# A change to a kernel

A Trainium2 kernel in raw Bass. Each change is traced through the code before it is run; then its result is given, and at the end why.

## The inputs

From the reference program:

~~~python
D_MODEL = 1024
BATCH = 1
SEQ = 256
DEPTH = 2
DEC_BATCH = 1
DEC_SEQ = 64
PAST_LEN = 512
CHUNK = 64
EPS = 1e-6
NEG_INF = -1e30
POOL_WINDOWS = (2, 4, 8, 16)
POOL_GROUPS = 4
POOL_GROUP_DIM = D_MODEL // 8
POOL_WIDTH = POOL_GROUPS * POOL_GROUP_DIM
POOL_HIST = 16 - 1
SWA_HEADS = 8
SWA_KV_HEADS = 2
SWA_HEAD_DIM = 64
SWA_GROUP = SWA_HEADS // SWA_KV_HEADS
SWA_WIDTH = SWA_HEADS * SWA_HEAD_DIM
SWA_KV_WIDTH = SWA_KV_HEADS * SWA_HEAD_DIM
WINDOW = 128
WINDOW_CHUNKS = WINDOW // CHUNK
BAND = WINDOW + CHUNK
NUM_BUCKETS = 32
MAX_DISTANCE = 128
MLA_HEADS = 8
MLA_NOPE_DIM = 64
MLA_ROPE_DIM = 32
MLA_QK_DIM = MLA_NOPE_DIM + MLA_ROPE_DIM
MLA_V_DIM = 64
MLA_Q_LORA = 384
MLA_KV_LORA = 256
MLA_WIDTH = MLA_HEADS * MLA_V_DIM
ROPE_THETA = 10000.0
Q_BLOCK = 128
N_BRANCH = 3
D_FF = -(-8 * D_MODEL // (3 * 256)) * 256
OFF_SWA_Q = POOL_WIDTH
OFF_SWA_K = OFF_SWA_Q + SWA_WIDTH
OFF_SWA_V = OFF_SWA_K + SWA_KV_WIDTH
OFF_MLA_Q = OFF_SWA_V + SWA_KV_WIDTH
~~~

The reference program's inputs, by name, type and shape:

~~~text
x_prompt: float32 [1, 256, 1024]
x_sample: float32 [1, 64, 1024]
cache_mla_latent: float32 [2, 1, 512, 256]
cache_mla_krope: float32 [2, 1, 512, 32]
cache_swa_k: float32 [2, 1, 128, 2, 64]
cache_swa_v: float32 [2, 1, 128, 2, 64]
state_pool: float32 [2, 1, 15, 512]
rel_bias: float32 [32, 8]
norm_mix: float32 [2, 1024]
w_in: float32 [2, 1024, 5024]
pool_w: float32 [2, 4, 128, 128]
pool_scale: float32 [2, 512]
swa_q_norm: float32 [2, 64]
swa_k_norm: float32 [2, 64]
swa_sink: float32 [2, 8]
mla_q_norm: float32 [2, 384]
mla_w_qup: float32 [2, 384, 768]
mla_kv_norm: float32 [2, 256]
mla_w_kvup: float32 [2, 256, 1024]
mla_qk_q_norm: float32 [2, 96]
mla_qk_k_norm: float32 [2, 96]
w_branch_pool: float32 [2, 512, 1024]
w_branch_swa: float32 [2, 512, 1024]
w_branch_mla: float32 [2, 512, 1024]
w_out: float32 [2, 1024, 1024]
norm_ffn: float32 [2, 1024]
w_gate_up: float32 [2, 1024, 5632]
w_down: float32 [2, 2816, 1024]
~~~

## The kernel

This version passes the check below. Parts that the changes do not touch are left out, as marked.

~~~python
import math
from contextlib import ExitStack
import concourse.bass as bass
import numpy as np
from concourse import mybir
F32 = mybir.dt.float32
F32R = mybir.dt.float32r
ALU = mybir.AluOpType
ACT = mybir.ActivationFunctionType
AX = mybir.AxisListType
ds = bass.ds
DEPTH, D, SEQ, DEC, PAST = 2, 1024, 256, 64, 512
T = SEQ + DEC
# ... lines 14 to 17 left out
CHUNK, WINDOW, BAND = 64, 128, 192
MH, QK, NOPE, ROPE = 8, 96, 64, 32
ROWS = NOPE + 2 * ROPE
# ... lines 21 to 24 left out
POOLS = (2, 4, 8, 16)
# ... lines 26 to 37 left out
NT = 131
QT = 6
ITEMS, SW_ITEMS = 9, 5
# ... lines 41 to 51 left out
def item_tile(i):
    return T_ATT + (4 + 3 * i if i < SW_ITEMS else BR_GATES + SW_ITEMS + 6 * (i - SW_ITEMS) + 5)
N_KV, N_Q, N_SWK, NNORM = 0, 1, 2, 3
NSTAT = NNORM + 2
C_MIX, C_FFN, C_PS, C_SWQ, C_SWK, C_MQ, C_MKV, C_GQ, C_GK, C_SINK, NPAR = 0, 8, 16, 20, 21, 22, 25, 27, 28, 29, 33
S_COR, S_EPS, S_OWN, NCS = 384, 448, 450, 452
K_ONES, K_BLK, K_ID, K_TAB, K_COR, K_EPS, K_ROW, K_NEG, NCST = 0, 128, 256, 384, 704, 768, 770, 898, 962
TABLE = ((0, 0, 64, 32), (0, 32, 64, 32), (0, 96, 64, 32), (1, 32, 96, 32),
# ... lines 60 to 72 left out
SWA = [(0, 64, 0, 0, None), (0, 128, 0, 0, None), (0, 192, 0, 1, 0), (64, 192, 1, 2, 1), (256, 192, 3, 4, 2)]
class Signals:
    def __init__(self, sem):
# ... lines 76 to 98 left out
        self.tile_full = sem("tile_full")
# ... lines 100 to 130 left out
        self.sq_mq = sem("sq_mq")
        self.mq_stat = sem("mq_stat")
# ... lines 133 to 147 left out
        self.own_parts = sem("own_parts")
        self.own_ready = sem("own_ready")
        self.kn_zero = sem("kn_zero")
        self.q_plain = sem("q_plain")
        self.q_sine = sem("q_sine")
        self.q_pair = sem("q_pair")
# ... lines 154 to 159 stand in the diff
        self.p_norm = sem("p_norm")
        self.pt_full = sem("pt_full")
        self.pt_copied = sem("pt_copied")
        self.pt_copied_act = sem("pt_copied_act")
        self.yp_high = sem("yp_high")
        self.ya_high = sem("ya_high")
# ... lines 166 to 184 left out
def trunk(nc, w_all, x_in, par_in, cst_in, rb_in, oh_in, lat_in, kr_in, swk_in, swv_in, hist_in,
          y_out, lat_out, kr_out, k_out, v_out, pool_out, scratch):
    base = [(nc.sbuf_base + 63) // 64 * 64]
    def at(name, shape, dt, offset):
        return nc.alloc_sbuf_tensor_at(name, shape, dt, offset=offset)
# ... lines 190 to 223 left out
    Kt = sb("Kt", [ROWS, MH, NKEY])
    V = sb("V", [128, 7, 512])
    rQ = base[0]
    Q = sb("Q", [ROWS, MH, T])
    rz = base[0]
# ... lines 229 to 231 left out
    base[0] = rz + 10240
    Kn = at("Kn", [128, 2, MH, ROWS], F32, rz)
    sqn = at("sqn", [128, 2, 512], F32, rz + 2 * MH * ROWS * 4)
    Vs = sb("Vs", [128, 5, 128])
    kT = sb("kT", [128, 448])
    qsr = at("qsr", [128, 4, T], F32, rQ)
    kvr = at("kvr", [128, 2, T], F32, rQ)
# ... lines 239 to 244 stand in the diff
    msum = at("msum", [128, 2, T], F32, r1 + (2 * KC + 2) * T * 4)
    gm = at("gm", [128, 2, T], F32, r1 + (2 * KC + 4) * T * 4)
    actH = at("actH", [128, FC, T], F32R, r1)
    actL = at("actL", [128, FC, T], F32R, r1 + FC * T * 4)
    r2 = base[0]
    G = sb("G", [128, 16, T])
    yAH = sb("yAH", [128, 8, T], F32R)
    yAL = sb("yAL", [128, 8, T], F32R)
    Ps = sb("Ps", [128, 4, BAND])
    PTs = sb("PTs", [128, 512])
    o = r2
# ... lines 256 to 276 left out
    o += NKEY * 4
    stdk = at("stdk", [128, 2, T], F32, o + 2 * KP * 4)
    sqm = at("sqm", [128, 4, T], F32, o)
    krn = at("krn", [128, KB, ROPE], F32, o)
    krs = at("krs", [128, KB, ROPE], F32, o + KB * ROPE * 4)
    ssq = at("ssq", [128, KB, MH], F32, o + 2 * KB * ROPE * 4)
    rk = at("rk", [128, KB, MH], F32, o + 2 * KB * ROPE * 4 + KB * MH * 4)
# ... lines 284 to 289 stand in the diff
    fab = at("fab", [128, 2, T], F32, r2 + 6 * T * 4)
    fp = at("fp", [128, 2, T], F32, r2 + 8 * T * 4)
    rb = at("rb", [32, 8], F32, rQ + 7 * T * 4)
    onehot = at("onehot", [32, 256], F32, rQ + 7 * T * 4 + 64)
    psum = nc.alloc_psum_tensor("psum", [128, 8, 512], F32)
    s = Signals(nc.alloc_semaphore)
    raw_ready = [nc.alloc_semaphore(f"raw_ready{i}") for i in range(RING)]
# ... lines 297 to 306 left out
    def col(c, l, rows=slice(0, 128), n=1):
        return par[rows, ds(l * NPAR + c, n)]
    ones = cst[:, K_ONES:K_ONES + 128]
    blk = cst[:, K_BLK:K_BLK + 128]
    ident = cst[:, K_ID:K_ID + 128]
    own = cst[:, S_OWN:S_OWN + 2]
# ... lines 313 to 378 left out
    def _(sp):
# ... lines 380 to 398 left out
        for i in range(1, EARLY):
            for q in range(RING):
# ... lines 401 to 405 left out
                if 4 <= n < 12:
                    table, row, at_row, rows = TABLE[n - 4]
                    sp.dma_start((cos, sin)[table][row:row + rows, :],
                                 cst_in[at_row:at_row + rows, K_TAB:K_TAB + T]).then_inc(s.tab_in, 16)
# ... lines 410 to 442 left out
    def _(pe):
        mm = nc.tensor.matmul
# ... lines 445 to 514 left out
        def rope_columns(l):
# ... lines 516 to 520 left out
            last.then_inc(s.tile_full, 1)
        def key_rows(l, kb):
# ... lines 523 to 529 left out
            elif kb == CACHED:
                pe.wait_ge(s.tile_free, l * NT + T_QL + 2)
# ... lines 532 to 545 left out
        def value_rows(l, kb):
# ... lines 547 to 551 left out
            elif kb == CACHED:
                pe.wait_ge(s.tile_free, l * NT + T_QL + 3)
# ... lines 554 to 565 left out
        def turn_keys(l, kb):
            pe.wait_ge(s.kn_rope, l * KB + kb + 1)
            pe.wait_ge(s.kn_ready, l * KB + kb + 1)
            for h in range(MH):
# ... lines 570 to 574 left out
                rows = fresh(kb)
# ... lines 576 to 579 left out
        def scores(l, i, part=0):
# ... lines 581 to 586 left out
            if i == SW_ITEMS and part == 0:
                pe.wait_ge(s.tile_free, l * NT + T_Q + MH)
                pe.wait_ge(s.q_pair, 4 * l + 4)
            if i < 5:
                k0, nk, _, _, _ = SWA[i]
                for tp in range(2):
                    for h in range(2):
                        for kv in range(2):
                            rows, half = slice(kv * 64, kv * 64 + 64), slice(h * 64, h * 64 + 64)
                            last = mm(psum[half, kv, tp * BAND:tp * BAND + nk], qw[rows, tp, i, half],
                                      kT[rows, k0:k0 + nk], start=True, stop=True)
                last.then_inc(s.s_full, 1)
                return
            def sample():
                for j in range(2):
                    for hq in range(2):
                        h = 2 * (i - 5) + hq
                        last = mm(psum[hq * 64:hq * 64 + 64, 2 + j, 0:SK], Q[:, h, SEQ:T],
                                  Kt[:, h, SEQ + j * SK:SEQ + (j + 1) * SK], start=True, stop=True)
                return last
            def prompt():
                for b, (bank, c0, _) in enumerate(PCHUNK):
                    nk = (b + 1) * CHUNK
                    for hq in range(2):
                        h = 2 * (i - 5) + hq
                        last = mm(psum[hq * 64:hq * 64 + 64, bank, c0:c0 + nk], Q[:, h, b * CHUNK:b * CHUNK + CHUNK],
                                  Kt[:, h, 0:nk], start=True, stop=True)
                return last
            if i == SW_ITEMS:
# ... lines 616 to 623 left out
        def turn(l, i):
            if i == 0:
                pe.wait_ge(s.mq_root, l + 1)
            pe.wait_ge(s.p_norm, l * ITEMS + i + 1)
            tr = nc.tensor.transpose
            if i < 5:
                second = SWA[i][4]
                for t in range(4):
                    k0 = 64 if second is not None and t % 2 else 0
                    last = tr(psum[:, 2, t * 128:t * 128 + 128], Ps[:, t, k0:k0 + 128], ident)
                if second is not None:
                    flat = Ps[:].rearrange("p t k -> p (t k)")
                    for kv in range(2):
                        c = 2 * kv * BAND + 128
                        last = tr(psum[:, 3, kv * 128:kv * 128 + 128], flat[:, c:c + 128], ident)
            else:
                for b, c0 in enumerate(TURNED):
                    tr(psum[:, b // 3, b % 3 * 128:b % 3 * 128 + 128], Pm[:, c0:c0 + 128], ident)
                for kk in range(4):
                    last = tr(psum[:, 2, kk * 128:kk * 128 + 128], Pm[:, 128 + kk * 128:256 + kk * 128], ident)
            last.then_inc(s.pt_full, 1)
# ... lines 645 to 651 stand in the diff
            if i == SW_ITEMS - 1:
                pe.wait_ge(s.tile_free, l * NT + t - 2)
            if i < 5:
# ... lines 655 to 684 stand in the diff
                    mm(psum[rows[hq], b, 128:256], V[:, 1, cols[hq]], pt[:, 4:6, rows[hq]], start=False, stop=True)
                for kk in range(5):
                    for hq in range(2):
                        c = 768 + kk * 128 + hq * 64
                        p = PTm[:, c:c + 64] if kk < 4 else pt[:, 0, rows[hq]]
                        last = mm(psum[rows[hq], b, SEQ:T], V[:, (3, 4, 5, 6, 2)[kk], cols[hq]], p,
                                  start=kk == 0, stop=kk == 4)
            last.then_inc(s.tile_full, 1)
        def gate(l, g):
            if g == BR_GATES:
                pe.wait_ge(s.tile_free, l * NT + item_tile(SW_ITEMS - 1) + 1)
            dense(l, gate_unit(g), gate_tile(g))
        def branch(l, u, t, yh, yl, k0):
            pe.wait_ge(s.split_ready, l * NU + u + 1)
            for m2 in range(2):
                open_tile(l, t + m2)
                for k in range(4):
                    last = products(psum[:, tbank(t + m2), 0:T], u % RING, (4 * m2 + k) * 128, 128,
                                    yh[:, k0 + k, :], yl[:, k0 + k, :], k == 0, k == 3)
                last.then_inc(s.tile_full, 1)
        def ffn_pair(l, j, q0):
            for q in (q0, q0 + 1):
                t = T_FFN + q
                pe.wait_ge(s.tile_free, l * NT + j * 4 + (t - 3))
# ... lines 709 to 713 left out
                last.then_inc(s.tile_full, 1)
        pe.wait_ge(s.warm_zero, 1)
        for _ in range(WARM):
            mm(psum[:, tbank(3), 0:T], ssum[:, 0:128], ssum[:], start=True, stop=True)
        for l in range(DEPTH):
# ... lines 719 to 725 left out
            if l == 0:
                pe.wait_ge(s.rb_in, 32)
                mm(psum[0:8, 3, 256:512], rb[:], onehot[:], start=True, stop=True).then_inc(s.brel_mm, 1)
# ... lines 729 to 755 left out
            pe.wait_ge(s.tile_free, l * NT + T_SV + 1)
            pe.wait_ge(s.cache_v, 16 * l + 16)
            for half in range(2):
                t = T_TV + half
                open_tile(l, t)
                for e, c0 in enumerate((VBLK[0:3], VBLK[3:5])[half]):
                    last = nc.tensor.transpose(psum[:, tbank(t), e * 128:e * 128 + 128], vT[:, c0:c0 + 128], ident)
                last.then_inc(s.tile_full, 1)
            pe.wait_ge(s.std_ready, l * NSTAT + NSTAT - 1)
            for tp in range(2):
                pe.wait_ge(s.sq_swq, 4 * l + 2 * tp + 2)
                for i in range(SW_ITEMS):
                    c = 32 + 4 * i + tp
                    for h in range(2):
                        half = slice(h * 64, h * 64 + 64)
                        last = mm(psum[half, 3, c:c + 3:2], sqw[:, tp, i, half], blk[:, 0:65:64], start=True, stop=True)
                last.then_inc(s.swq_stat, 1)
            pe.wait_ge(s.split_ready, l * NU + U_PW + 1)
            for g in range(4):
# ... lines 775 to 777 left out
                products(psum[:, tbank(t), 0:T], U_PW % RING, g * 128, 128, dH[:, g, :], dL[:, g, :], True, True) \
                    .then_inc(s.tile_full, 1)
            pe.wait_ge(s.cq_ready, 3 * l + 3)
            for q in range(QT):
                t = T_Q + q
                open_tile(l, t)
                pe.wait_ge(s.split_ready, l * NU + U_QUP + q // 2 + 1)
                for c in range(3):
                    e = 8 * (q // 2) + 3 * (q % 2) + c
                    last = products(psum[:, tbank(t), 0:T], (U_QUP + e // 8) % RING, (e % 8) * 128, 128,
                                    cqH[:, c, :], cqL[:, c, :], c == 0, c == 2)
                last.then_inc(s.tile_full, 1 if q < QT - 1 else MH - QT + 1)
            if l == 0:
# ... lines 791 to 804 stand in the diff
                gate(l, 3 + 2 * i)
                turn(l, i)
                scores(l, i + 1)
                values(l, i)
            for j in range(4):
                i = SW_ITEMS + j
                scores(l, i, part=1)
# ... lines 812 to 816 left out
            for r in range(4):
# ... lines 818 to 820 left out
                if r == 0:
                    pe.wait_ge(s.tile_free, l * NT + item_tile(ITEMS - 1) + 1)
# ... lines 823 to 832 left out
            pe.wait_ge(s.tile_free, l * NT + T_FFN - 2)
            two_dense(l, U_FFN, (tbank(T_FFN), tbank(T_FFN + 1)), AH, AL, s.h_ready, 16 * l + 8, s.tile_full,
# ... lines 835 to 839 left out
            for half in range(2):
                if half == 1:
                    pe.wait_ge(s.tile_free, l * NT + NT)
# ... lines 843 to 857 left out
    def _(act):
        A = nc.scalar.activation
        def high(l, u):
# ... lines 861 to 865 left out
            if U_QUP <= u < U_QUP + 3:
                for out, src in qup_pieces(u, raw, WH):
                    ins = nc.scalar.copy(out, src)
                ins.then_inc(s.high_ready, 1)
                return
            nc.scalar.copy(home(u)[0], raw[:, u % RING, :]).then_inc(s.high_ready, 2 if u == U_QL else 1)
        def rope_half(l):
            act.wait_ge(s.tile_full, l * NT + T_KR + 1)
            nc.scalar.copy(krt[64:128, 1, :], psum[0:64, tbank(T_KR), 0:T]).then_inc(s.kr_half, 1)
# ... lines 875 to 881 left out
        def cached_high(l, part):
            keys = (slice(T, T + 128), slice(T + 128, NKEY))[part]
            act.wait_ge(s.cache_lat[part], 16 * l + 16)
            nc.scalar.copy(ckvH[:, :, keys], ckv[:, :, keys]).then_inc(s.ckv_cache_high, 1)
        def norm_chunk(l, which, k, high=True, square=True):
            if high:
                act.wait_ge(s.x_ready, 16 * l + 8 * which + k + 1)
                A(AH[:, k, :], X[:, k, :], ACT.Copy, scale=col((C_MIX, C_FFN)[which] + k, l)).then_inc(s.h_high, 1)
            if square:
                if k >= 4:
                    act.wait_ge(s.sq_used, 16 * l + 8 * which + k - 3)
                A(SQ[:, k % 4, :], X[:, k, :], ACT.Square).then_inc(s.sq_ready, 1)
        def window_query(l, t):
            act.wait_ge(s.tile_free, l * NT + T_SQ + t + 1)
# ... lines 896 to 899 left out
        def root(l, n, rows, width, count, e=eps):
# ... lines 901 to 906 left out
            A(stdk[0:rows, n % 2, 0:width], psum[0:rows, sbank(idx), 0:width], ACT.Sqrt, scale=1.0 / count,
              bias=e[0:rows]).then_inc(s.std_ready, 1)
        def rope_rows(l, part):
# ... lines 910 to 912 left out
            nc.scalar.copy(krn[:, b0:b1, :], src).then_inc(s.kr_rows, 1)
            A(krs[:, b0:b1, :], src, ACT.Square).then_inc(s.kr_square, 1)
        def key_square(l, kb):
# ... lines 916 to 918 left out
            A(sqn[:, kb % 2, :], psum[:, kbank(kb), :], ACT.Square).then_inc(s.k_square, 1)
        def value_copy(l, kb):
            rows = fresh(kb)
            act.wait_ge(s.v_full, l * KB + kb + 1)
            nc.scalar.copy(V[rows, VSLOT[kb], :], psum[rows, kbank(kb) + 1, :]).then_inc(s.v_ready, 1)
        def key_root(l, kb):
# ... lines 925 to 927 left out
            A(rk[:, kb, :], ssq[:, kb, :], ACT.Sqrt, scale=1.0 / QK, bias=krm[:, 1, kb:kb + 1]).then_inc(s.k_std, 1)
        def key_columns(l, kb):
# ... lines 930 to 933 left out
            A(Kt[:, 0:4, KEY0[kb] + r0:KEY0[kb] + 128],
              psum[:, 0, :].rearrange("p (h n) -> p h n", h=4)[:, :, r0:128], ACT.Copy,
              scale=kgain[:]).then_inc(s.kt_act, 1)
        def query_pair(l, n):
            if n % 2:
                act.wait_ge(s.tile_free, l * NT + T_Q + n // 2 + 1)
            else:
                act.wait_ge(s.q_turned, 2 * l + n // 2 + 1)
            nc.scalar.copy(Q[NOPE:ROWS, 2 * n + 1, :], Q[NOPE:ROWS, 2 * n, :]).then_inc(s.q_pair, 1)
        def root_stream(l, which):
            idx = 0 if which == 0 else NSTAT - 1
            act.wait_ge(s.stat_full, l * NSTAT + idx + 1)
            A(stdk[:, 0, 0:T], psum[:, sbank(idx), 0:T], ACT.Sqrt, scale=1.0 / D, bias=eps).then_inc(s.std_ready, 1)
        def gate_tanh(l, g):
            act.wait_ge(s.tile_free, l * NT + gate_tile(g) + 1)
            A(G[:, g, :], G[:, g, :], ACT.Tanh, scale=0.5).then_inc(s.gate_ready, 1)
        def softmax_exp(l, i):
            act.wait_ge(s.s_sub, l * ITEMS + i + 1)
            if i < 5:
                nk = SWA[i][1]
                A(small[:, 12:16], small[:, 8:12], ACT.Exp)
                for t in range(4):
                    ins = A(Ps[:, t, 0:nk], Ps[:, t, 0:nk], ACT.Exp, bias=small[:, 4 + t:5 + t],
                            accum_out=small[:, 16 + t:17 + t])
                ins.then_inc(s.p_ready, 1)
                return
            c = 5 * (i - SW_ITEMS)
            for k, (b, c0, p0) in enumerate(PCHUNK):
                n = (k + 1) * CHUNK
                A(Pm[:, p0:p0 + n], psum[:, b, c0:c0 + n], ACT.Exp, scale=rq[:, c + k:c + k + 1],
                  bias=small[:, 24 + k:25 + k], accum_out=small[:, 8 + k:9 + k])
# ... lines 965 to 973 stand in the diff
            nc.scalar.copy(PTm[:, 768:1280], psum[:, 2, :]).then_inc(s.pt_copied_act, 1)
        def branch_high(l, i):
            act.wait_ge(s.tile_full, l * NT + item_tile(i) + 1)
            if i < 5:
                for tp in range(2):
                    ins = nc.scalar.copy(yAH[:, 2 * tp:2 * tp + 2, i * 64:i * 64 + 64], window_out(i, tp))
                ins.then_inc(s.ya_high, 1)
                return
            nc.scalar.copy(yAH[:, i - 1, :], psum[:, tbank(item_tile(i)), 0:T]).then_inc(s.ya_high, 1)
        def ffn_high(l, j, f_off):
            act.wait_ge(s.fp_ready, l * FC + j * 2 + (f_off + 1))
            A(actH[:, ds(j * 2 + f_off, 1), :].rearrange("p a n -> p (a n)"), fp[:, f_off % 2, :], ACT.Copy,
              scale=0.5).then_inc(s.act_high, 1)
        def ffn_pair(l, j, p, first=False):
            for q in (2 * p, 2 * p + 1):
# ... lines 989 to 991 left out
                else:
                    u = U_FFN + q + LEAD
                    act.wait_ge(raw_ready[u % RING], (l * (NU // RING) + j + (u // RING + 1)) * 16)
                    act.wait_ge(s.tile_full, l * NT + j * 4 + (T_FFN + q))
                    nc.scalar.copy(WH[:, u % RING, :], raw[:, u % RING, :]).then_inc(s.high_ready, 1)
                if q == 2 * p:
                    if not (first and p == 0):
                        ffn_high(l, j, p - 1)
                    act.wait_ge(s.tile_free, l * NT + j * 4 + (T_FFN + 2 * p + 1))
                    A(fth[:, p, :], fa[:, p, :], ACT.Tanh, scale=0.5).then_inc(s.th_ready, 1)
        act.wait_ge(s.warm_zero, 1)
        A(small[:, 31:32], ssum[:, 0:1], ACT.Sqrt)
# ... lines 1004 to 1009 left out
        for l in range(DEPTH):
# ... lines 1011 to 1061 left out
            act.wait_ge(s.tile_free, l * NT + T_KV + 2)
            A(SQ[:, 0:2, :], kvr[:], ACT.Square).then_inc(s.sq_kv, 1)
# ... lines 1064 to 1066 left out
            nc.scalar.copy(ckvH[:, 0, 0:T], ckv[:, 0, 0:T]).then_inc(s.ckv_high, 1)
            act.wait_ge(s.ckv_second, l + 1)
            nc.scalar.copy(ckvH[:, 1, 0:T], ckv[:, 1, 0:T]).then_inc(s.ckv_high, 1)
# ... lines 1070 to 1074 left out
            for kb in range(CACHED, KB):
# ... lines 1076 to 1080 left out
                else:
                    act.wait_ge(s.tile_free, l * NT + T_QL + 3)
                    A(SQ[:, 0:3, :], qlr[:], ACT.Square).then_inc(s.sq_q, 1)
# ... lines 1084 to 1089 left out
            for q in range(10):
# ... lines 1091 to 1093 left out
                if q == 5:
                    act.wait_ge(s.tile_free, l * NT + T_POOL + 4)
# ... lines 1096 to 1098 left out
                    act.wait_ge(s.tile_free, l * NT + T_SK + 1)
                    A(SQ[:, 3, 0:SEQ], kT[:, 0:SEQ], ACT.Square)
                    A(SQ[:, 3, SEQ:T], kT[:, 384:448], ACT.Square).then_inc(s.sq_swk, 1)
# ... lines 1102 to 1110 left out
                if q == 1:
                    act.wait_ge(s.stat_applied, l * NNORM + N_Q + 1)
                    nc.scalar.copy(cqH[:], qlr[:]).then_inc(s.cq_high, 1)
                if 4 <= q < 8:
                    act.wait_ge(s.d_ready, 4 * l + q - 3)
                    nc.scalar.copy(dH[:, q - 4, :], tR[:, (q - 4) % 3, :]).then_inc(s.d_high, 1)
# ... lines 1117 to 1119 left out
            A(rw[:], psum[:, 3, 32:52], ACT.Sqrt, scale=1.0, bias=eps64).then_inc(s.swq_root, 1)
            for g in range(4):
                act.wait_ge(s.tile_full, l * NT + T_PY + g + 1)
                A(yPH[:, g, :], psum[:, tbank(T_PY + g), 0:T], ACT.Copy, scale=col(C_PS + g, l)).then_inc(s.yp_high, 1)
# ... lines 1124 to 1126 left out
            for n in range(4):
                t = T_Q + (1, 3, 4, 5)[n]
                act.wait_ge(s.tile_full, l * NT + t + 1)
                for e in range(2):
                    ins = nc.scalar.copy(Q[0:NOPE, 2 * n + e, :], psum[64 * e:64 * e + 64, tbank(t), 0:T])
                ins.then_inc(s.q_plain, 1)
# ... lines 1133 to 1137 left out
            for g in range(2):
                if g > 0:
                    high(l, U_GATE + g + LEAD)
                act.wait_ge(s.q_plain, 4 * l + 4)
                if g == 0:
                    act.wait_ge(s.stat_applied, l * NNORM + N_SWK + 1)
                else:
                    query_pair(l, 2)
# ... lines 1146 to 1154 stand in the diff
            act.wait_ge(s.cache_k, 16 * l + 16)
# ... lines 1156 to 1162 stand in the diff
            softmax_exp(l, 0)
            for i in range(SW_ITEMS):
                high(l, gate_unit(2 + 2 * i) + LEAD)
                if i > 0:
                    gate_tanh(l, 2 * i)
                    gate_tanh(l, 2 * i + 1)
                high(l, gate_unit(3 + 2 * i) + LEAD)
                turned(l, i)
                if i + 1 < SW_ITEMS:
                    softmax_exp(l, i + 1)
                branch_high(l, i)
            for j in range(4):
                i = SW_ITEMS + j
# ... lines 1176 to 1185 left out
            for r in range(4):
# ... lines 1187 to 1189 left out
                for q in range(2):
                    act.wait_ge(s.tile_free, l * NT + t0 + q + 1)
                    A(gm[:, q, :], gm[:, q, :], ACT.Tanh, scale=0.5).then_inc(s.gate_ready, 1)
                high(l, u0 + 2 + LEAD)
                for q in range(2):
                    m = 2 * r + q
                    act.wait_ge(s.msum_ready, 8 * l + m + 1)
                    A(BH[:, m, :], msum[:, q, :], ACT.Copy, scale=0.5).then_inc(s.m_high, 1)
# ... lines 1198 to 1222 left out
    def _(dve):
        v = nc.vector
        TT, STT = v.tensor_tensor, v.scalar_tensor_tensor
        step = [0]
        def link(l, ins):
            ins.then_inc(s.dve_step, 1)
            step[0] += 1
            dve.wait_ge(s.dve_step, l * DVE_STEPS + step[0])
        def low(l, u):
            wh, wl = home(u)
            dve.wait_ge(s.high_ready, l * NU + u + 1)
            if u == U_QUP:
                for (out, src), (high, _) in zip(qup_pieces(u, raw, WL), qup_pieces(u, raw, WH)):
                    ins = TT(out, src, high.bitcast(F32), ALU.subtract)
                ins.then_inc(s.split_ready, 1)
# ... lines 1238 to 1243 left out
        def full_tile(l, t):
            dve.wait_ge(s.tile_full, l * NT + t + 1)
            return psum[:, tbank(t), :]
        def scaled(l, t, out):
            p = full_tile(l, t)
            TT(out, p[:, 0:T], rstd[:], ALU.mult).then_inc(s.tile_free, 1)
        def norm_low(l, which, k):
            dve.wait_ge(s.h_high, 16 * l + 8 * which + k + 1)
            STT(AL[:, k, :], X[:, k, :], col((C_MIX, C_FFN)[which] + k, l), AH[:, k, :].bitcast(F32),
                ALU.mult, ALU.subtract).then_inc(s.h_ready, 1)
# ... lines 1254 to 1262 left out
        def rope_mean(l, part):
# ... lines 1264 to 1267 left out
            v.tensor_scalar(krm[:, 1, b], krm[:, 0, b], 1.0 / QK, EPS, ALU.mult, ALU.add).then_inc(s.kr_mean, 1)
        def key_scale(l, kb):
# ... lines 1270 to 1280 left out
            TT(Kn[:, kb % 2, :, 0:NOPE], psum[:, kbank(kb), :].rearrange("p (h d) -> p h d", h=MH),
               rk[:, kb, :, None].to_broadcast([128, MH, NOPE]), ALU.mult).then_inc(s.kn_ready, 1)
        def key_columns(l, kb):
# ... lines 1284 to 1287 left out
            v.tensor_scalar(Kt[:, 4:8, KEY0[kb] + r0:KEY0[kb] + 128],
                            psum[:, 1, :].rearrange("p (h n) -> p h n", h=4)[:, :, r0:128],
                            kgain[:], None, ALU.mult).then_inc(s.kt_dve, 1)
# ... lines 1291 to 1294 left out
        def branch_low(l, i):
            t = item_tile(i)
            dve.wait_ge(s.ya_high, l * ITEMS + i + 1)
            if i < 5:
                for tp in range(2):
                    yh, yl = (y[:, 2 * tp:2 * tp + 2, i * 64:i * 64 + 64] for y in (yAH, yAL))
                    ins = TT(yl, window_out(i, tp), yh.bitcast(F32), ALU.subtract)
            else:
                ins = TT(yAL[:, i - 1, :], psum[:, tbank(t), 0:T], yAH[:, i - 1, :].bitcast(F32), ALU.subtract)
            ins.then_inc(s.tile_free, 1)
        def gate_out(l, g):
            p = full_tile(l, gate_tile(g))
            TT(G[:, g, :], p[:, 0:T], rstd[:], ALU.mult).then_inc(s.tile_free, 1)
        def softmax_start(l, i):
            dve.wait_ge(s.s_full, l * ITEMS + i + 1)
            if i < 5:
                nk = SWA[i][1]
                sink = sink2[:]
                P = Ps[:, :, 0:nk]
                for t in range(4):
                    ins = STT(Ps[:, t, 0:nk], psum[:, t // 2, (t % 2) * BAND:(t % 2) * BAND + nk],
                              rw[:, 4 * i + t:4 * i + t + 1], bias[:, t, BAND - nk:BAND], ALU.mult, ALU.add)
                link(l, ins)
                link(l, v.tensor_reduce(small[:, 0:4], P, AX.X, ALU.max))
                link(l, TT(small[:, 24:28], small[:, 0:4], sink, ALU.max))
                v.tensor_scalar(small[:, 4:8], small[:, 24:28], -1.0, None, ALU.mult)
                TT(small[:, 8:12], sink, small[:, 24:28], ALU.subtract).then_inc(s.s_sub, 1)
                return
            if i == SW_ITEMS:
# ... lines 1324 to 1327 left out
            c = 5 * (i - SW_ITEMS)
            STT(small[:, 24:29], small[:, 0:5], -1.0, rq[:, c:c + 5], ALU.mult, ALU.mult).then_inc(s.s_sub, 1)
        def softmax_end(l, i):
            dve.wait_ge(s.p_ready, l * ITEMS + i + 1)
            if i < 5:
                nk = SWA[i][1]
                P = Ps[:, :, 0:nk]
                if nk < 128:
                    v.memset(Ps[:, :, nk:128], 0.0)
                link(l, TT(small[:, 20:24], small[:, 16:20], small[:, 12:16], ALU.add))
                link(l, v.reciprocal(small[:, 20:24], small[:, 20:24]))
                TT(P, P, small[:, 20:24, None].to_broadcast([128, 4, nk]), ALU.mult).then_inc(s.p_norm, 1)
                return
            link(l, v.reciprocal(small[:, 16:21], small[:, 8:13]))
            for k, (p0, n) in enumerate(((0, 64), (640, 128), (768, 192), (1024, 256), (64, 576))):
                ins = v.tensor_scalar(Pm[:, p0:p0 + n], Pm[:, p0:p0 + n], small[:, 16 + k:17 + k], None, ALU.mult)
# ... lines 1344 to 1350 stand in the diff
            ins.then_inc(s.pt_copied, 1)
        def branch_out(l, b, m):
            p = full_tile(l, branch_tile(b, m))
            dve.wait_ge(s.gate_ready, 24 * l + 8 * b + m + 1)
            G_ = G[:, 8 * b + m, :]
            STT(G_, G_, 1.0, p[:, 0:T], ALU.add, ALU.mult).then_inc(s.tile_free, 1)
        def query_rope(l, r):
            if r == 1:
                dve.wait_ge(s.tile_free, l * NT + T_Q + 1)
            p = full_tile(l, T_Q + 2 * r)
            for c in range(4):
                src, dst = (slice(32 * b, 32 * b + 32) for b in (c, c ^ 1))
                ins = TT(ssum[dst], p[src, 0:T], sin[src], ALU.mult)
            ins.then_inc(s.q_sine, 1)
            dve.wait_ge(s.q_sine, 2 * l + r + 1)
            link(l, TT(p[:, 0:T], p[:, 0:T], cos, ALU.mult))
            for c in range(2):
                half = slice(64 * c, 64 * c + 64)
                ins = TT(Q[NOPE:ROWS, 4 * r + 2 * c, :], p[half, 0:T], ssum[half], ALU.add)
                ins.then_inc(s.tile_free if c else s.q_turned, 1)
        def ffn_product(l, j, f_off):
# ... lines 1372 to 1374 left out
            STT(fp[:, p, :], fth[:, p, :], 1.0, fab[:, p, :], ALU.add, ALU.mult).then_inc(s.fp_ready, 1)
        def ffn_low(l, j, f_off):
            dve.wait_ge(s.fp_ready, l * FC + j * 2 + (f_off + 1))
            dve.wait_ge(s.act_high, l * FC + j * 2 + (f_off + 1))
            STT(actL[:, ds(j * 2 + f_off, 1), :].rearrange("p a n -> p (a n)"), fp[:, f_off % 2, :], 0.5,
                actH[:, ds(j * 2 + f_off, 1), :].rearrange("p a n -> p (a n)").bitcast(F32),
                ALU.mult, ALU.subtract).then_inc(s.act_ready, 1)
        def ffn_pair(l, j, p, first=False):
# ... lines 1383 to 1385 left out
            for q, out in ((2 * p, fa), (2 * p + 1, fb)):
# ... lines 1387 to 1392 left out
                dve.wait_ge(s.tile_full, l * NT + j * 4 + (T_FFN + q + 1))
                TT(out[:, p, :], psum[:, tbank(T_FFN + q), 0:T], rstd[:], ALU.mult).then_inc(s.tile_free, 1)
# ... lines 1395 to 1402 left out
        for l in range(DEPTH):
# ... lines 1404 to 1406 left out
            for kb in range(CACHED):
                key_scale(l, kb)
                if kb == 0:
                    dve.wait_ge(s.gains_in, 32)
                    TT(kgain[QK:ROWS], gains[QK:ROWS, l, 1:2], gains[QK:ROWS, l, 0:1], ALU.mult).then_inc(s.gains, 1)
# ... lines 1412 to 1430 left out
            TT(WF[:], raw[:, U_KR % RING, :].rearrange("p (k c) -> p k c", k=KC)[:, :, 0:64],
               col(C_MIX, l, n=KC)[:, :, None].to_broadcast([128, KC, 64]), ALU.mult).then_inc(s.split_ready, 1)
# ... lines 1433 to 1442 left out
            dve.wait_ge(s.tile_free, l * NT + T_KR + 1)
# ... lines 1444 to 1448 left out
            STT(ckv[:, 0, 0:T], kvr[:, 0, :], col(C_MKV, l), r, ALU.mult, ALU.mult).then_inc(s.stat_applied, 1)
            STT(ckv[:, 1, 0:T], kvr[:, 1, :], col(C_MKV + 1, l), r, ALU.mult, ALU.mult).then_inc(s.ckv_second, 1)
            scaled(l, T_QL, qlr[:, 0, :])
            for c in range(2):
                dve.wait_ge(s.ckv_high, 2 * l + c + 1)
                ins = TT(ckvL[:, c, 0:T], ckv[:, c, 0:T], ckvH[:, c, 0:T].bitcast(F32), ALU.subtract)
            ins.then_inc(s.ckv_ready, 1)
# ... lines 1456 to 1462 left out
            for q in range(10):
# ... lines 1464 to 1477 left out
                if q == 0:
                    key_columns(l, KB - 1)
                    r = recip(l, N_Q, 128, T)
                    for c in range(3):
                        ins = STT(qlr[:, c, :], qlr[:, c, :], col(C_MQ + c, l), r, ALU.mult, ALU.mult)
# ... lines 1483 to 1486 left out
                if 3 <= q < 7:
# ... lines 1488 to 1492 left out
                    for a, b, n in ((HIST, 0, SEQ), (2 * HIST + SEQ, SEQ, DEC)):
                        ins = STT(tR[:, g % 3, b:b + n], ws[:, a:a + n], 1.0 / POOLS[g], full[:, g, a:a + n],
# ... lines 1495 to 1540 left out
            for h in range(2):
                for kv in range(2):
                    ins = v.tensor_copy(sink2[h * 64:h * 64 + 64, 2 * kv:2 * kv + 2],
# ... lines 1544 to 1615 left out
    def _(pool):
        g_ = nc.gpsimd
        step = [0]
        def link(l, ins):
            ins.then_inc(s.pool_step, 1)
            step[0] += 1
            pool.wait_ge(s.pool_step, l * POOL_STEPS + step[0])
        def sum_squares(l, which, k0=1, k1=KC):
            c = 16 * l + 8 * which
            for k in range(k0, k1):
                pool.wait_ge(s.sq_ready, c + k + 1)
                if k == 1:
                    g_.tensor_tensor(ssum[:], SQ[:, 0, :], SQ[:, 1, :], ALU.add).then_inc(s.sq_used, 2)
                else:
                    pool.wait_ge(s.sq_used, c + k)
                    g_.tensor_tensor(ssum[:], ssum[:], SQ[:, k % 4, :], ALU.add).then_inc(s.sq_used, 1)
        def low(l, u):
            pool.wait_ge(s.high_ready, l * NU + u + 1)
            if U_QUP <= u < U_QUP + 3:
                for (out, src), (high, _) in zip(qup_pieces(u, raw, WL), qup_pieces(u, raw, WH)):
                    ins = g_.tensor_tensor(out, src, high.bitcast(F32), ALU.subtract)
                ins.then_inc(s.split_ready, 1)
# ... lines 1638 to 1640 left out
        def ab(l, j, p):
            pool.wait_ge(s.tile_free, l * NT + j * 4 + (T_FFN + 2 * p + 2))
            g_.tensor_tensor(fab[:, p, :], fa[:, p, :], fb[:, p, :], ALU.mult).then_inc(s.ab_ready, 1)
        def sum_query_squares(l):
            pool.wait_ge(s.sq_q, l + 1)
            link(l, g_.tensor_tensor(SQ[:, 0, :], SQ[:, 0, :], SQ[:, 1, :], ALU.add))
            g_.tensor_tensor(SQ[:, 0, :], SQ[:, 0, :], SQ[:, 2, :], ALU.add).then_inc(s.q_sum, 1)
        def rope_keys(l, kb):
# ... lines 1649 to 1655 left out
            for a, at_heads in enumerate((slice(4, 16, 11), slice(6, 14, 7))):
                ins = g_.tensor_tensor(groups[:, :, at_heads, :],
                                       krn[:, kb:kb + 1, None, a * 16:a * 16 + 16].to_broadcast([128, MH // 2, 2, 16]),
                                       scale[:, :, :, None].to_broadcast([128, MH // 2, 2, 16]), ALU.mult)
            ins.then_inc(s.kn_rope, 1)
        for l in range(DEPTH):
# ... lines 1662 to 1664 left out
            g_.memset(Kn[:, :, :, NOPE:ROWS], 0.0).then_inc(s.kn_zero, 1)
# ... lines 1666 to 1676 left out
            g_.tensor_tensor(SQ[:, 0, :], SQ[:, 0, :], SQ[:, 1, :], ALU.add).then_inc(s.kv_sum, 1)
# ... lines 1678 to 1685 left out
            g_.memset(full[:, :, 0:HIST], 0.0).then_inc(s.hist_zero, 1)
# ... lines 1687 to 1689 left out
            for g in range(4):
                pool.wait_ge(s.tile_free, l * NT + T_POOL + g + 1)
# ... lines 1692 to 1696 left out
                for e in range(g + 1):
                    d = 1 << e
                    lo = (1 << (e + 1)) - 1
                    out = (wsum, wsum2)[g % 2][:, e % 2, :]
                    link(l, g_.tensor_tensor(out[:, lo:FULLW], src[:, lo:FULLW], src[:, lo - d:FULLW - d], ALU.add))
                    src = out
                g_.tensor_tensor(src[:, HIST:HIST + 16], src[:, HIST:HIST + 16], cor[:, g, :], ALU.mult) \
                    .then_inc(s.win_ready, 1)
# ... lines 1705 to 1710 stand in the diff
                for m in (2 * j, 2 * j + 1):
                    pool.wait_ge(s.tile_free, l * NT + branch_tile(1, m) + 1)
                    g_.tensor_tensor(G[:, m, :], G[:, m, :], G[:, 8 + m, :], ALU.add).then_inc(s.gsum_ready, 1)
            for m in range(KC):
                pool.wait_ge(s.tile_free, l * NT + T_MERGE + 4 * (m // 2) + 2 + m % 2 + 1)
                pool.wait_ge(s.gsum_ready, 8 * l + m + 1)
                if m >= 2:
                    pool.wait_ge(s.m_ready, 8 * l + m - 1)
                g_.tensor_tensor(msum[:, m % 2, :], mt[:, m % 2, :], G[:, m, :], ALU.add).then_inc(s.msum_ready, 1)
# ... lines 1720 to 1728 left out
def kernel(x_prompt, x_sample, cache_mla_latent, cache_mla_krope, cache_swa_k, cache_swa_v,
# ... lines 1730 to 1777 left out
    def cols(g):
# ... lines 1779 to 1847 left out
~~~

## The check

Each version is built for the chip and then run in the instruction-level simulator with its race detector on. The run must end, and the outputs must be finite and agree with the reference within bounds. A version can fail by a data race, a semaphore race, a deadlock, NaN or inf, wrong values, a read of memory that it has not written, or a refusal by the build. The simulator fills memory that was never written with NaN and refuses most reads of bytes that still belong to an earlier tile.

## Change 1, to the kernel above

~~~diff
--- before.py
+++ after.py
@@ -154,6 +154,7 @@
         self.q_turned = sem("q_turned")
         self.hist_zero = sem("hist_zero")
         self.pad_rows = sem("pad_rows")
+        self.own_rows = sem("own_rows")
         self.s_full = sem("s_full")
         self.s_sub = sem("s_sub")
         self.p_ready = sem("p_ready")
@@ -239,6 +240,7 @@
     qlr = at("qlr", [128, 3, T], F32, rQ + 4 * T * 4)
     Pm = at("Pm", [128, 1280], F32, rz)
     PTm = at("PTm", [128, 1280], F32, rz + 1408 * 4)
+    Vz = at("Vz", [128, 512], F32, rz + (1408 + 1280) * 4)
     BH = at("BH", [128, KC, T], F32R, r1)
     BL = at("BL", [128, KC, T], F32R, r1 + KC * T * 4)
     mt = at("mt", [128, 2, T], F32, r1 + 2 * KC * T * 4)
@@ -284,6 +286,7 @@
     krm = at("krm", [128, 2, KB], F32, o + 2 * KB * ROPE * 4 + 2 * KB * MH * 4)
     o += 2 * KP * 4 + 2 * T * 4
     assert o <= nc.sbuf_usable_end and base[0] <= nc.sbuf_usable_end, (o, base[0], nc.sbuf_usable_end)
+    sqm2 = at("sqm2", [128, 4, T], F32, r2 + 2 * T * 4)
     fa = at("fa", [128, 2, T], F32, r2)
     fb = at("fb", [128, 2, T], F32, r2 + 2 * T * 4)
     fth = at("fth", [128, 2, T], F32, r2 + 4 * T * 4)
@@ -645,7 +648,6 @@
         def values(l, i):
             t = item_tile(i)
             open_tile(l, t)
-            pe.wait_ge(s.pt_copied, l * ITEMS + i + 1)
             b = tbank(t)
             if i == 0:
                 pe.wait_ge(s.tile_free, l * NT + T_TV + 2)
@@ -655,30 +657,35 @@
                 first, second = SWA[i][2:4], SWA[i][4]
                 dims = [slice(kv * 64, kv * 64 + 64) for kv in range(2)]
                 if second is None:
+                    pe.wait_ge(s.pt_copied_act, l * ITEMS + i + 1)
+                    pe.wait_ge(s.pt_copied, l * ITEMS + i + 1)
                     for kv in range(2):
                         last = mm(psum[dims[kv], b, 0:256], Vs[:, first[0], dims[kv]], PTs[:, kv * 256:kv * 256 + 256],
                                   start=True, stop=True)
                 else:
-                    pe.wait_ge(s.pt_copied_act, 7 * l + i - 1)
+                    pe.wait_ge(s.pt_copied_act, l * ITEMS + i + 1)
                     for tp in range(2):
                         rows = slice(tp * 64, tp * 64 + 64)
                         for kv in range(2):
                             mm(psum[dims[kv], (even_bank(i), b)[tp], 0:128], V2[rows, second, dims[kv]],
                                P2[rows, kv * 128:kv * 128 + 128], start=True, stop=False)
+                    pe.wait_ge(s.pt_copied, l * ITEMS + i + 1)
                     for tp in range(2):
                         for kv in range(2):
                             c = (2 * kv + tp) * 128
                             last = mm(psum[dims[kv], (even_bank(i), b)[tp], 0:128], Vs[:, first[tp], dims[kv]],
                                       PTs[:, c:c + 128], start=False, stop=True)
             else:
-                pe.wait_ge(s.pt_copied_act, 7 * l + i - 1)
+                pe.wait_ge(s.pt_copied_act, l * ITEMS + i + 1)
+                pe.wait_ge(s.pt_copied, l * ITEMS + i + 1)
                 if i == SW_ITEMS:
                     pe.wait_ge(s.pad_rows, l + 1)
+                    pe.wait_ge(s.own_rows, 2 * l + 2)
                 rows = [slice(0, 64), slice(64, 128)]
                 cols = [slice((2 * (i - 5) + hq) * 64, (2 * (i - 5) + hq) * 64 + 64) for hq in range(2)]
                 pt = PTm[:, 0:768].rearrange("k (c q) -> k c q", c=6)
                 for hq in range(2):
-                    mm(psum[rows[hq], b, 0:64], V[0:64, 0, cols[hq]], pt[0:64, 0, rows[hq]], start=True, stop=True)
+                    mm(psum[rows[hq], b, 0:64], Vz[:, cols[hq]], pt[:, 0, rows[hq]], start=True, stop=True)
                 for hq in range(2):
                     mm(psum[rows[hq], b, 64:256], V[:, 0, cols[hq]], pt[:, 1:4, rows[hq]], start=True, stop=False)
                 for hq in range(2):
@@ -791,14 +798,15 @@
                 pe.wait_ge(s.own_ready, 1)
             for g in range(2):
                 gate(l, g)
-                for h in range(4 * g, 4 * g + 4, 2):
-                    pe.wait_ge(s.sq_mq, 8 * l + h + 2)
-                    for b in range(5):
-                        c = 5 * (h // 2) + b
-                        for hq in range(2):
-                            last = mm(psum[hq * 64:hq * 64 + 64, 3, c:c + 1], sqm[:, (h + hq) % 4, b * 64:b * 64 + 64],
-                                      own[:, hq:hq + 1], start=True, stop=True)
-                    last.then_inc(s.mq_stat, 2)
+            for h in range(0, MH, 2):
+                pe.wait_ge(s.sq_mq, 8 * l + h + 2)
+                sq = (sqm, sqm2)[h // 4]
+                for b in range(5):
+                    c = 5 * (h // 2) + b
+                    for hq in range(2):
+                        last = mm(psum[hq * 64:hq * 64 + 64, 3, c:c + 1], sq[:, (h + hq) % 4, b * 64:b * 64 + 64],
+                                  own[:, hq:hq + 1], start=True, stop=True)
+            last.then_inc(s.mq_stat, 1)
             scores(l, 0)
             for i in range(SW_ITEMS):
                 gate(l, 2 + 2 * i)
@@ -965,9 +973,10 @@
             A(Pm[:, 64:640].rearrange("p (a n) -> p a n", a=2), psum[:, 2:4, 0:SK], ACT.Exp, scale=rq[:, c + 4:c + 5],
               bias=small[:, 28:29], accum_out=small[:, 12:13]).then_inc(s.p_ready, 1)
         def turned(l, i):
+            act.wait_ge(s.pt_full, l * ITEMS + i + 1)
             if i < 2:
+                nc.scalar.copy(PTs[:, 256:512], psum[:, 2, 256:512]).then_inc(s.pt_copied_act, 1)
                 return
-            act.wait_ge(s.pt_full, l * ITEMS + i + 1)
             if i < SW_ITEMS:
                 nc.scalar.copy(P2[:], psum[:, 3, 0:256]).then_inc(s.pt_copied_act, 1)
                 return
@@ -1146,9 +1155,7 @@
                     query_pair(l, 3)
                 for h in range(4 * g, 4 * g + 4):
                     act.wait_ge(s.q_pair, 4 * l + 2 * g + 2)
-                    if h >= 4:
-                        act.wait_ge(s.mq_stat, 8 * l + h - 3)
-                    A(sqm[:, h % 4, :], Q[:, h, :], ACT.Square).then_inc(s.sq_mq, 1)
+                    A((sqm, sqm2)[g][:, h % 4, :], Q[:, h, :], ACT.Square).then_inc(s.sq_mq, 1)
                 if g == 0:
                     high(l, U_GATE + g + LEAD)
             act.wait_ge(s.stat_applied, l * NNORM + N_SWK + 1)
@@ -1156,7 +1163,7 @@
             for e, c0 in ((0, 128), (1, 320)):
                 act.dma_start(k_out[ds(l * 2 + e, 1)].rearrange("a p n -> (a p) n"),
                               kT[:, c0:c0 + WINDOW]).then_inc(s.out_k, 16)
-            act.wait_ge(s.mq_stat, 8 * l + 8)
+            act.wait_ge(s.mq_stat, l + 1)
             A(rq[:], psum[:, 3, 0:20], ACT.Sqrt, scale=1.0 / QK, bias=eps).then_inc(s.mq_root, 1)
             gate_tanh(l, 0)
             gate_tanh(l, 1)
@@ -1344,7 +1351,9 @@
             ins.then_inc(s.p_norm, 1)
         def turned(l, i):
             dve.wait_ge(s.pt_full, l * ITEMS + i + 1)
-            if i < 5:
+            if i < 2:
+                ins = v.tensor_copy(PTs[:, 0:256], psum[:, 2, 0:256])
+            elif i < 5:
                 ins = v.tensor_copy(PTs[:], psum[:, 2, :])
             else:
                 ins = v.tensor_copy(PTm[:, 0:768].rearrange("p (a n) -> p a n", a=2), psum[:, 0:2, 0:384])
@@ -1705,6 +1714,9 @@
             pool.wait_ge(s.split_ready, l * NU + U_PW + LEAD - 1)
             for u in range(U_PW - 1, gate_unit(BR_GATES)):
                 low(l, u + LEAD)
+            pool.wait_ge(s.tile_full, l * NT + item_tile(SW_ITEMS - 1) + 1)
+            g_.memset(Vz[64:128, :], 0.0).then_inc(s.own_rows, 1)
+            g_.tensor_copy(Vz[0:64, :], V[0:64, 0, :]).then_inc(s.own_rows, 1)
             for j in range(4):
                 for u in range(3):
                     low(l, gate_unit(BR_GATES + j) + u + LEAD)
~~~

### Trace

1. The hunks, in order.
- New semaphore `own_rows`.
- New tile `Vz` [128, 512] fp32 at `rz + (1408 + 1280) * 4`.
- New tile `sqm2` [128, 4, T] at `r2 + 2 * T * 4`.
- PE `values`: the common `pt_copied` wait moves into the three branches; `pt_copied_act` targets become `l * ITEMS + i + 1`; a wait on `own_rows`; the first MLA matmul takes `Vz` over 128 rows.
- PE query statistics: moved after both gates, reading `sqm`/`sqm2`, one `mq_stat` increment per layer, bank 3.
- ACT `turned`: for i < 2 copies `psum[:, 2, 256:512]` into `PTs[:, 256:512]` and increments `pt_copied_act`.
- ACT squares go to `(sqm, sqm2)[g]`; the `mq_stat` wait for h >= 4 is dropped.
- ACT root waits for `mq_stat >= l + 1`.
- DVE `turned`: for i < 2 copies only `psum[:, 2, 0:256]`.
- Pool: after a `tile_full` wait, a memset and a copy fill `Vz`.

2. `pt_copied_act` counts. ACT now increments once for each i in 0..8, which is 9 = ITEMS per layer. The PE targets are 1 (l=0, i=0), 5 (i=4), 9 (i=8), 10 (l=1, i=0) and 18 (l=1, i=8). The old form `7 * l + i - 1` counted seven increments for i = 2..8, and the new form matches nine. `SWA[0][4]` and `SWA[1][4]` are None, so i = 0 and 1 take the branch that waits on both semaphores before reading `PTs`. For i = 2..4 the `P2` matmuls follow `pt_copied_act` and the `PTs` matmuls follow `pt_copied`. Each read of `PTs` or `P2` stands behind its writer.

3. Does moving the `pt_copied` wait expose a bank for i = 2..4? The first matmuls write `even_bank(i)` and `b` while DVE may still be reading bank 2. A conflict needs one of those banks to be 2. The definitions of `even_bank` and `tbank` are left out, so this stays unresolved.

4. `mq_stat` and `sq_mq`. PE increments `mq_stat` by 1 on the last matmul (h = 6, b = 4, hq = 1). The Trainium skill, "TensorE: Matmul & The Clock Gate", states that matmuls start and end in program order, so that increment covers all 40. ACT waits for `l + 1`: 1, then 2. `sq_mq` still rises 8 per layer, and the PE waits are 2, 4, 6, 8, then 10 to 16. For h = 4, `sq = sqm2` with slots 0 and 1, which ACT writes for g = 1 with `h % 4` = 0, 1. For h = 6 the slots are 2 and 3. The dropped wait guarded reuse of the `sqm` slots, and those slots are now written once per layer.

Could the new order deadlock? PE runs `gate(l, 1)` before waiting on `sq_mq`. ACT squares heads 0..3 and runs `high` without any wait on `mq_stat`, so the printed lines form no cycle.

5. Bytes of `sqm2`. T = 320, so a row of `G` is 1280 bytes. `sqm2` spans r2 + 2560 to r2 + 7680, which is `G[:, 2:6, :]`. `gate_out` for g = 0 and 1 writes rows 0 and 1, outside that span. Row 2 is written by `gate_out(l, 2)` after `full_tile` of `gate_tile(2)`. PE issues that gate after the statistics matmuls, so they have finished reading `sqm2`. Earlier users of these bytes are the tiles placed from `o = r2` in lines that are left out.

6. `Vz` placement and fill. `PTm` starts at rz + 5632 and holds 5120 bytes, ending at rz + 10752. `Vz` spans rz + 10752 to rz + 12800. `base[0] = rz + 10240` places `Vs` ([128, 5, 128], 2560 bytes) at rz + 10240 to rz + 12800, so `Vz` overlays the upper part of `Vs`.

Is `Vs` still being read? Its last reader is `values(l, 4)`, whose final matmul increments `tile_full`. Pool waits for `l * NT + item_tile(SW_ITEMS - 1) + 1` before both writes, so the overlay is ordered. The memset (partitions 64..127) and the copy (0..63) are disjoint, in SBUF, and legal on GpSimd. Each increments `own_rows`, and PE waits for `2 * l + 2`: 2, then 4. `V[0:64, 0, :]` comes from `value_copy`, long before the tile that Pool waits for, through waits in lines left out.

The new matmul contracts 128 rows. `pt[64:128, 0]` is copied by DVE from bank 0, columns 0:128, and meets zero rows of `Vz`. Those values are transposed entries of `Pm[:, 64:128]` if `TURNED[0]` is 0, which are normalised probabilities and therefore finite. `TURNED` is left out. The sample matmul with kk = 4 reads the same `pt[:, 0, rows[hq]]` over all 128 rows, which fits that layout.

7. Bank 2 for i = 0. PE `turn` writes four transposes, `psum[:, 2, t * 128:t * 128 + 128]`, then `last.then_inc(s.pt_full, 1)`, giving `pt_full` = 1.
- DVE: `dve.wait_ge(s.pt_full, l * ITEMS + i + 1)`, then `v.tensor_copy(PTs[:, 0:256], psum[:, 2, 0:256])`.
- ACT: `act.wait_ge(s.pt_full, l * ITEMS + i + 1)`, then `nc.scalar.copy(PTs[:, 256:512], psum[:, 2, 256:512])`.

Both read bank 2 on all 128 partitions, so all four quadrants are shared.

8. Does anything order the two reads? In ACT's loop, `turned(l, 0)` follows two `high` calls, which concern weight rings. ACT waits on `pt_copied` nowhere in `turned`. DVE's copy follows `softmax_end`, which feeds `p_norm` to PE, and it waits on `pt_copied_act` nowhere in `turned`. The same increment of `pt_full` releases both engines.

The Trainium skill, "PSUM — Partial Sum Buffer", states that two different engines on one bank and quadrant collide, a ScalarE read against a VectorE read included, even at disjoint columns. Before the change ACT returned at once for i < 2. For i = 2..4 it reads bank 3 while DVE reads bank 2. For i >= 5 it reads bank 2 while DVE reads banks 0 and 1. Only the new split puts both engines on one bank. It occurs at i = 0 and 1 of each layer, first at l = 0, i = 0.

9. Remaining accesses. ACT's write of `PTs[:, 256:512]` at i = 1 follows `pt_full` = 2, which PE raises in `turn(l, 1)` after `values(l, 0)` has read `PTs`. PE rewrites bank 2 in `turn(l, 1)` only after `values(l, 0)` has waited on both copies.

10. Weighing. The semaphore counts agree, and the `Vz` overlay is closed by the `tile_full` wait. The `sqm2` overlay comes earlier in time, but a fault there depends on lines that are left out, as does the point in step 3. The unordered pair of reads on bank 2 is present in the printed lines on every schedule, since no semaphore separates them. The forecast is a PSUM bank conflict between ACT and DVE at the first window item of layer 0, reported as a data race.

Verdict before the run: it fails with a data race (chance of passing: 10 in 100).

### Result

The version failed with a data race.

~~~text
PsumBankConflict: PSUM bank conflict (core 0): Activation READ(psum) and the earlier DVE READ(psum) both use PSUM bank 2, partitions 0-31, and nothing orders them: the earlier instruction is DVE instruction #174 and engine Activation is only synchronized with DVE instructions through #171.
Prior Instruction I-8399 : DVE TensorCopy wait:S[pt_full]>=1 out=[dt.float32@PTs_101_set:[[512, 128], [1, 256]]] in=[dt.float32@psum_set+1024:[[4096, 128], [1, 256]]]  update:S[pt_copied]++1
Current Instruction I-6852 : ACT TensorCopy wait:S[pt_full]>=1 out=[dt.float32@PTs_101_set+256:[[512, 128], [1, 256]]] in=[dt.float32@psum_set+1280:[[4096, 128], [1, 256]]]  update:S[pt_copied_act]++1
~~~

## Trying a fix

Step 8 found this fault: `pt_full` releases both DVE's read at `psum_set+1024` and ACT's at `psum_set+1280`, both in bank 2. ACT is synchronized with DVE only through #171, not #174. A repair can separate banks or order reads; bank 3 keeps the split copies unordered.

~~~diff
--- before.py
+++ after.py
@@ -634,5 +634,6 @@
                 for t in range(4):
                     k0 = 64 if second is not None and t % 2 else 0
-                    last = tr(psum[:, 2, t * 128:t * 128 + 128], Ps[:, t, k0:k0 + 128], ident)
+                    bank, c0 = (3, t * 128 - 256) if i < 2 and t >= 2 else (2, t * 128)
+                    last = tr(psum[:, bank, c0:c0 + 128], Ps[:, t, k0:k0 + 128], ident)
                 if second is not None:
                     flat = Ps[:].rearrange("p t k -> p (t k)")
@@ -976,5 +977,5 @@
             act.wait_ge(s.pt_full, l * ITEMS + i + 1)
             if i < 2:
-                nc.scalar.copy(PTs[:, 256:512], psum[:, 2, 256:512]).then_inc(s.pt_copied_act, 1)
+                nc.scalar.copy(PTs[:, 256:512], psum[:, 3, 0:256]).then_inc(s.pt_copied_act, 1)
                 return
             if i < SW_ITEMS:
~~~

For items 0 and 1, DVE reads bank 2 and ACT bank 3. The new write to bank 3 follows `mq_root`, hence ACT's roots of that bank; its reuse in `turn(l, 1)` and `turn(l, 2)` follows the `pt_copied_act` waits in `values`. The order in `PTs` and all counts stay. Left-out users of the `sqm2` and `Vz` bytes, or `even_bank`, may still hide a second fault, which is the main risk. Chance of passing: 77 in 100.

The patched version failed with a data race.

~~~text
RaceCondition: Serialization hazard (Pool instruction with Q7 core 4 writing SBUF partitions 64-79 then Pool instruction with Q7 core 0 writing SBUF partitions 64-79): the earlier instruction is Pool instruction #75 and engine Pool is only synchronized with Pool instructions through #72 when the current instruction issues; two Q7 cores both reading, or both writing, the same 16 SBUF partitions at the same time can corrupt data and hang the Pool engine (seen on trn2 hardware). Make the Pool engine wait for the earlier instruction's completion before it issues the current one.
Earlier instruction:
I-9954 :  PL TensorTensor wait:S[high_ready]>=37 out=[dt.float32r@WL_55_set:[[4096, 128], [1, 1024]]] in=[dt.float32@raw_52_set:[[4096, 128], [1, 1024]], dt.float32@WH_53_set:[[4096, 128], [1, 1024]]] op=AluOpType.subtract  update:S[split_ready]++1
Current instruction:
[cut]
~~~

### A second try, on top of the first

The run no longer shows the bank 2 conflict; another fault, hidden by it, appears. Pool instruction #75 is the `low` subtraction over 128 partitions (`high_ready` >= 37), where core 4 writes partitions 64-79. The current instruction's text is cut, but core 0 on 64-79 fits `g_.memset(Vz[64:128, :], 0.0)`: cores are counted from the operand's start, 64. The `tile_full` wait orders Pool behind PE, while Pool is synchronized with its own work only through #72. A repair can keep each core on its own partitions or await both neighbours. Starting the memset at partition 0 also removes the opposite conflict, core 0 here against core 4 in the next `low`. The memset then covers the rows of the `tensor_copy`, so that copy must wait for it; `own_rows` at 2 * l + 1 supplies this without touching `POOL_STEPS`.

~~~diff
--- before.py
+++ after.py
@@ -1717,5 +1717,6 @@
                 low(l, u + LEAD)
             pool.wait_ge(s.tile_full, l * NT + item_tile(SW_ITEMS - 1) + 1)
-            g_.memset(Vz[64:128, :], 0.0).then_inc(s.own_rows, 1)
+            g_.memset(Vz[:], 0.0).then_inc(s.own_rows, 1)
+            pool.wait_ge(s.own_rows, 2 * l + 1)
             g_.tensor_copy(Vz[0:64, :], V[0:64, 0, :]).then_inc(s.own_rows, 1)
             for j in range(4):
~~~

Memset, copy and neighbouring `low` subtractions all start at partition 0, so core k keeps partitions 16k to 16k+15. The copy waits for `own_rows` 1, then 3; PE still waits for 2, then 4, and both increments remain. Rows 0 to 63 of `Vz` were already written after the `tile_full` wait, so the overlay gains no bytes. The remaining risk lies in left-out accesses: `TURNED`, output transfers from the `Vs` bytes, and layer 1's reuse of them. Chance of passing: 82 in 100.

The patched version passed the check.

The run confirms that both reported faults are gone and that the checked outputs agree; the patched version was not run on a chip. The patch cures the faults: ACT and DVE read separate banks, and the Pool cores stay aligned. The split copies keep their overlap. The memset now clears 64 rows that the copy rewrites, and the copy waits for it. The bank hunk had no passing run alone.

## Why change 1 failed

Two rules decide the case. The Trainium skill, "PSUM — Partial Sum Buffer", has two engines collide on one bank and quadrant even when both read disjoint columns. Before the change ACT returned at once for i < 2, so DVE read the bank alone. Where the copies overlap on a chip, that page reports an error status and wrong data for colliding readers, so the harm is real (chip not run).

The second rule is that a Pool instruction's Q7 cores are counted from its operand's start partition, and consecutive Pool instructions do not hold the cores back for one another. Two cores can then be on the same 16 partitions at once, a hazard that is real on trn2. Before the change nothing stood between these 128-partition subtractions; the memset starting at partition 64 shifted the cores. The message's text of the current instruction is cut, so the memset is inferred from core 0 on partitions 64-79; the run that passed after its start was moved to partition 0 bears this out.

The trace in hindsight. The forecast was right. Steps 7 and 8 decided it and hold.

Step 6 examined the bytes, the partitions and the order against PE, but not which Q7 core serves which partitions. It set the memset against the copy and left out the `low` subtractions around them, so the second fault went unseen until the first was gone.

Step 3 (`even_bank`, `tbank`), step 5 (earlier users of the `sqm2` bytes) and step 6 (`TURNED`, the ordering of `V`) rested on left-out lines. The patched version keeps `sqm2`, the moved `pt_copied` waits and the place of `Vz`, and it passed, which settles those points for the simulator only.

To carry over. When a PSUM evacuation is split between ScalarE and VectorE, check that the two halves lie in different banks or quadrants, or that a semaphore orders them. Unordered accesses by the two engines to disjoint columns of one bank and quadrant still collide, reads included. When a Pool instruction starts at another partition than its neighbours, count the Q7 cores from each start. Where two different cores would both read or both write the same 16 partitions, align the starts or wait in between; instructions on separate groups of partitions do not meet in this way.
